# Retention mixer, last layer: looser waits and swapped banks around the attention products, and the output projection's first half-products moved into the end of the last head

A Trainium2 kernel in raw Bass, reviewed for correctness before it was run.

## The reference

~~~python
import math
import jax, jax.numpy as jnp
from jax import lax
import numpy as np
D_MODEL = 1024
BATCH = 1
SEQ = 128
DEPTH = 2
DEC_BATCH = 1
DEC_SEQ = 1024
PAST_LEN = 128
GRID_W = 64
N_EVEN = (DEPTH + 1) // 2
N_ODD = DEPTH // 2
A_WIDTH = D_MODEL // 2
A_HEADS = 4
A_HEAD_DIM = A_WIDTH // A_HEADS
F_MIN = 1e-30
B_WIDTH = D_MODEL - A_WIDTH
HYENA_ORDER = 2
FILTER_EMB = 33
FILTER_HID = 64
SHORT_CONV = 3
DECAY_TARGET = 1e-2
FAST_DECAY = 0.3
SLOW_DECAY = 1.5
C_HEADS = 4
C_HEAD_DIM = D_MODEL // C_HEADS
ROPE_BASE = 10000.0
N_EXPERTS = 16
EXPERT_FF = 1408
CAP_FACTOR = 2
CHUNK = 64
LN_EPS = 1e-5
DN_ALPHA = (2 * DEPTH) ** 0.25
DN_BETA = (8 * DEPTH) ** -0.25
EVEN_IN = 5 * A_WIDTH + 3 * B_WIDTH
ODD_IN = 4 * D_MODEL
F32 = jnp.float32
kernel_name = 'hgrn2_hyena_retention_ecmoe_diffusion_step'
def layer_norm(x, g, b):
    xf = x.astype(F32)
    mu = jnp.mean(xf, -1, keepdims=True)
    var = jnp.mean(jnp.square(xf - mu), -1, keepdims=True)
    return ((xf - mu) * lax.rsqrt(var + LN_EPS) * g.astype(F32) + b.astype(F32)).astype(x.dtype)
def modulation(cond, w, b):
    m = jax.nn.silu(cond) @ w + b
    return jnp.split(m[..., None, :], 6, axis=-1)
def chunk_scan(q, k, v, log_f, s0):
    bn, L, H, _ = q.shape
    n = L // CHUNK
    def blocks(t):
        return t.astype(F32).reshape(bn, n, CHUNK, H, t.shape[-1]).transpose(1, 0, 3, 2, 4)
    qc, kc, vc, gc = blocks(q), blocks(k), blocks(v), blocks(log_f)
    mask = jnp.tril(jnp.ones((CHUNK, CHUNK), dtype=bool))[:, :, None]
    scalar = log_f.shape[-1] == 1
    def step(S, inp):
        qb, kb, vb, gb = inp
        b = jnp.cumsum(gb, axis=-2)
        inter = jnp.einsum('bhtd,bhde->bhte', qb * jnp.exp(b), S)
        diff = b[..., :, None, :] - b[..., None, :, :]
        rel = jnp.where(mask, jnp.exp(jnp.minimum(diff, 0.0)), 0.0)
        if scalar:
            att = jnp.einsum('bhtd,bhsd->bhts', qb, kb) * rel[..., 0]
        else:
            att = jnp.einsum('bhtd,bhsd,bhtsd->bhts', qb, kb, rel)
        intra = jnp.einsum('bhts,bhse->bhte', att, vb)
        b_end = b[..., -1:, :]
        S = S * jnp.swapaxes(jnp.exp(b_end), -1, -2) + jnp.einsum('bhsd,bhse->bhde', kb * jnp.exp(b_end - b), vb)
        return S, inter + intra
    s_fin, o = lax.scan(step, s0.astype(F32), (qc, kc, vc, gc))
    o = o.transpose(1, 0, 3, 2, 4).reshape(bn, L, H, v.shape[-1])
    return o, s_fin
def bidir_scan(q, k_f, k_b, v, lf_f, lf_b, s0):
    o_f, s_f = chunk_scan(q, k_f, v, lf_f, s0[:, 0])
    rev = lambda t: jnp.flip(t, axis=1)
    o_b, s_b = chunk_scan(rev(q), rev(k_b), rev(v), rev(lf_b), s0[:, 1])
    return o_f + rev(o_b), jnp.stack([s_f, s_b], axis=1)
def short_conv(x, w, b):
    L = x.shape[1]
    pad = SHORT_CONV // 2
    xp = jnp.pad(x, ((0, 0), (pad, pad), (0, 0)))
    return sum(xp[:, j:j + L] * w[j] for j in range(SHORT_CONV)) + b
def hyena_filters(L, w1, b1, w2, b2, w3, freq):
    t = jnp.linspace(0.0, 1.0, L, dtype=F32)[:, None]
    bands = (FILTER_EMB - 1) // 2
    ang = (2.0 * math.pi / L) * jnp.arange(L, dtype=F32)[:, None] * jnp.linspace(1e-4, bands - 1, bands, dtype=F32)[None, :]
    z = jnp.concatenate([t, jnp.cos(ang), -jnp.sin(ang)], axis=-1)
    f = freq.astype(F32)
    hdn = jnp.sin(f[0] * (z @ w1.astype(F32) + b1.astype(F32)))
    hdn = jnp.sin(f[1] * (hdn @ w2.astype(F32) + b2.astype(F32)))
    filt = (hdn @ w3.astype(F32)).reshape(L, HYENA_ORDER, 2, B_WIDTH)
    deltas = jnp.abs(jnp.linspace(math.log(DECAY_TARGET) / SLOW_DECAY, math.log(DECAY_TARGET) / FAST_DECAY, B_WIDTH, dtype=F32))
    return filt * jnp.exp(-t * deltas)[:, None, None, :]
def bidir_long_conv(u, h_fwd, h_bwd, d):
    L = u.shape[1]
    k = jnp.concatenate([h_fwd, jnp.zeros_like(h_fwd[:1]), jnp.flip(h_bwd[1:], axis=0)], axis=0)
    y = jnp.fft.irfft(jnp.fft.rfft(u, n=2 * L, axis=1) * jnp.fft.rfft(k, axis=0)[None], n=2 * L, axis=1)[:, :L]
    return y + u * d
def hyena(v, gates, filt, d):
    z = v
    for o in range(HYENA_ORDER):
        z = gates[o] * bidir_long_conv(z, filt[:, o, 0], filt[:, o, 1], d[o].astype(F32))
    return z
def rope_2d(x):
    L = x.shape[1]
    n_rows = L // GRID_W
    rows = jnp.repeat(jnp.arange(n_rows), GRID_W)
    cols = jnp.tile(jnp.arange(GRID_W), n_rows)
    half = C_HEAD_DIM // 2
    quarter = half // 2
    inv = ROPE_BASE ** (-jnp.arange(quarter, dtype=F32) / quarter)
    def rot(xa, pos):
        a = pos.astype(F32)[:, None] * inv
        cos, sin = jnp.cos(a)[None, :, None, :], jnp.sin(a)[None, :, None, :]
        x1, x2 = xa[..., :quarter], xa[..., quarter:]
        return jnp.concatenate([x1 * cos - x2 * sin, x1 * sin + x2 * cos], axis=-1)
    xf = x.astype(F32)
    return jnp.concatenate([rot(xf[..., :half], rows), rot(xf[..., half:], cols)], axis=-1).astype(x.dtype)
def ec_moe(h, router, w1, w3, w2):
    bn, N, _ = h.shape
    cap = CAP_FACTOR * N // N_EXPERTS
    aff = jax.nn.softmax(jnp.einsum('bnd,de->ben', h, router).astype(F32), axis=1)
    gate, idx = lax.top_k(aff, cap)
    bidx = jnp.arange(bn)[:, None, None]
    xs = h[bidx, idx]
    hid = jax.nn.silu(jnp.einsum('becd,edf->becf', xs, w1)) * jnp.einsum('becd,edf->becf', xs, w3)
    out = jnp.einsum('becf,efd->becd', hid, w2) * gate[..., None].astype(h.dtype)
    return jnp.zeros_like(h).at[bidx, idx].add(out)
def even_mixer(u, s0, w_in, w_out, lb, norm_w, conv_w, conv_b, fw1, fb1, fw2, fb2, fw3, freq, fbias):
    bn, L, _ = u.shape
    proj = u @ w_in
    q, i, zf, zb, g = jnp.split(proj[..., :5 * A_WIDTH], 5, axis=-1)
    hv, hx1, hx2 = jnp.split(short_conv(proj[..., 5 * A_WIDTH:], conv_w, conv_b).astype(F32), 3, axis=-1)
    heads = lambda t: t.reshape(bn, L, A_HEADS, A_HEAD_DIM)
    def forget(z, lbd):
        z = z.astype(F32)
        f = lbd + (1.0 - lbd) * jax.nn.sigmoid(z)
        log_f = jnp.log(jnp.maximum(f, F_MIN))
        return heads(log_f), heads((1.0 - lbd) * jax.nn.sigmoid(-z))
    lf_f, k_f = forget(zf, lb[0])
    lf_b, k_b = forget(zb, lb[1])
    o, s_new = bidir_scan(heads(jax.nn.silu(q.astype(F32))), k_f, k_b, heads(i), lf_f, lf_b, s0)
    o = o * lax.rsqrt(jnp.mean(o * o, -1, keepdims=True) + LN_EPS) * norm_w.astype(F32).reshape(A_HEADS, A_HEAD_DIM)
    y_a = o.reshape(bn, L, A_WIDTH) * jax.nn.silu(g.astype(F32))
    filt = hyena_filters(L, fw1, fb1, fw2, fb2, fw3, freq)
    y_b = hyena(hv, (hx1, hx2), filt, fbias)
    y = jnp.concatenate([y_a, y_b], axis=-1).astype(u.dtype) @ w_out
    return y, s_new
def retention_mixer(u, s0, latent, w_in, w_out, decay_logit):
    bn, L, _ = u.shape
    q, k, v, g = jnp.split(u @ w_in, 4, axis=-1)
    heads = lambda t: t.reshape(bn, L, C_HEADS, C_HEAD_DIM)
    q, k, v = heads(q), heads(k) * (C_HEAD_DIM ** -0.5), heads(v)
    if latent:
        q, k = rope_2d(q), rope_2d(k)
    log_gamma = jax.nn.log_sigmoid(decay_logit.astype(F32))
    lf = lambda d: jnp.broadcast_to(log_gamma[d][None, None, :, None], (bn, L, C_HEADS, 1))
    o, s_new = bidir_scan(q, k, k, v, lf(0), lf(1), s0)
    mu = jnp.mean(o, -1, keepdims=True)
    var = jnp.mean(jnp.square(o - mu), -1, keepdims=True)
    o = (o - mu) * lax.rsqrt(var + LN_EPS)
    y = (o.reshape(bn, L, D_MODEL) * jax.nn.silu(g.astype(F32))).astype(u.dtype) @ w_out
    return y, s_new
def setup_inputs(seed: int = 0) -> dict:
    key = jax.random.key(seed)
    ks = iter(jax.random.split(key, 40))
    def nrm(shape, scale=1.0):
        return jax.random.normal(next(ks), shape, F32) * scale
    even_cols = jnp.concatenate([jnp.ones(A_WIDTH), jnp.full(A_WIDTH, DN_BETA), jnp.ones(3 * A_WIDTH),
                                 jnp.full(B_WIDTH, DN_BETA), jnp.ones(2 * B_WIDTH)]).astype(F32)
    odd_cols = jnp.concatenate([jnp.ones(2 * D_MODEL), jnp.full(D_MODEL, DN_BETA), jnp.ones(D_MODEL)]).astype(F32)
    ret_init = jnp.log(2.0 ** (5.0 + jnp.arange(C_HEADS, dtype=F32)) - 1.0)
    return {
        'x_prompt': nrm((BATCH, SEQ, D_MODEL)),
        'x_sample': nrm((DEC_BATCH, DEC_SEQ, D_MODEL)),
        'state_hgrn': nrm((DEC_BATCH, N_EVEN, 2, A_HEADS, A_HEAD_DIM, A_HEAD_DIM), 0.5),
        'state_ret': nrm((DEC_BATCH, N_ODD, 2, C_HEADS, C_HEAD_DIM, C_HEAD_DIM), 0.3),
        'c': nrm((DEC_BATCH, D_MODEL)),
        'c_ctx': nrm((D_MODEL,)),
        'ada_w': nrm((DEPTH, D_MODEL, 6 * D_MODEL), D_MODEL ** -0.5),
        'ada_b': nrm((DEPTH, 6 * D_MODEL), 0.02),
        'ln_g': 1.0 + nrm((DEPTH, 2, D_MODEL), 0.02),
        'ln_b': nrm((DEPTH, 2, D_MODEL), 0.02),
        'even_w_in': nrm((N_EVEN, D_MODEL, EVEN_IN), D_MODEL ** -0.5) * even_cols,
        'even_w_out': nrm((N_EVEN, D_MODEL, D_MODEL), DN_BETA * D_MODEL ** -0.5),
        'hgrn_lb': nrm((N_EVEN, 2, A_WIDTH), 0.5),
        'hgrn_norm_w': 1.0 + nrm((N_EVEN, A_WIDTH), 0.02),
        'hyena_conv_w': nrm((N_EVEN, SHORT_CONV, 3 * B_WIDTH), SHORT_CONV ** -0.5),
        'hyena_conv_b': nrm((N_EVEN, 3 * B_WIDTH), 0.02),
        'hyena_w1': nrm((N_EVEN, FILTER_EMB, FILTER_HID), FILTER_EMB ** -0.5),
        'hyena_b1': nrm((N_EVEN, FILTER_HID), 0.02),
        'hyena_w2': nrm((N_EVEN, FILTER_HID, FILTER_HID), FILTER_HID ** -0.5),
        'hyena_b2': nrm((N_EVEN, FILTER_HID), 0.02),
        'hyena_w3': nrm((N_EVEN, FILTER_HID, HYENA_ORDER * 2 * B_WIDTH), 0.1 * FILTER_HID ** -0.5),
        'hyena_freq': 1.0 + nrm((N_EVEN, 2, FILTER_HID), 0.02),
        'hyena_bias': nrm((N_EVEN, HYENA_ORDER, B_WIDTH)),
        'odd_w_in': nrm((N_ODD, D_MODEL, ODD_IN), D_MODEL ** -0.5) * odd_cols,
        'odd_w_out': nrm((N_ODD, D_MODEL, D_MODEL), DN_BETA * D_MODEL ** -0.5),
        'ret_decay': ret_init + nrm((N_ODD, 2, C_HEADS), 0.1),
        'moe_router': nrm((DEPTH, D_MODEL, N_EXPERTS), D_MODEL ** -0.5),
        'moe_w1': nrm((DEPTH, N_EXPERTS, D_MODEL, EXPERT_FF), D_MODEL ** -0.5),
        'moe_w3': nrm((DEPTH, N_EXPERTS, D_MODEL, EXPERT_FF), D_MODEL ** -0.5),
        'moe_w2': nrm((DEPTH, N_EXPERTS, EXPERT_FF, D_MODEL), DN_BETA * EXPERT_FF ** -0.5),
    }
def reference(x_prompt, x_sample, state_hgrn, state_ret, c, c_ctx, ada_w, ada_b, ln_g, ln_b,
              even_w_in, even_w_out, hgrn_lb, hgrn_norm_w, hyena_conv_w, hyena_conv_b,
              hyena_w1, hyena_b1, hyena_w2, hyena_b2, hyena_w3, hyena_freq, hyena_bias,
              odd_w_in, odd_w_out, ret_decay, moe_router, moe_w1, moe_w3, moe_w2):
    lb_soft = jax.nn.softmax(hgrn_lb.astype(F32), axis=0)
    lb_all = jnp.cumsum(lb_soft, axis=0) - lb_soft[0]
    def trunk(h, cond, latent, hgrn_cache, ret_cache):
        bn = h.shape[0]
        hgrn_states, ret_states = [], []
        for l in range(DEPTH):
            j = l // 2
            sh1, sc1, g1, sh2, sc2, g2 = modulation(cond, ada_w[l], ada_b[l])
            u = h * (1.0 + sc1) + sh1
            if l % 2 == 0:
                s0 = hgrn_cache[:, j] if latent else jnp.zeros((bn, 2, A_HEADS, A_HEAD_DIM, A_HEAD_DIM), F32)
                mix, s_new = even_mixer(u, s0, even_w_in[j], even_w_out[j], lb_all[j], hgrn_norm_w[j],
                                        hyena_conv_w[j], hyena_conv_b[j], hyena_w1[j], hyena_b1[j],
                                        hyena_w2[j], hyena_b2[j], hyena_w3[j], hyena_freq[j], hyena_bias[j])
                hgrn_states.append(s_new)
            else:
                s0 = ret_cache[:, j] if latent else jnp.zeros((bn, 2, C_HEADS, C_HEAD_DIM, C_HEAD_DIM), F32)
                mix, s_new = retention_mixer(u, s0, latent, odd_w_in[j], odd_w_out[j], ret_decay[j])
                ret_states.append(s_new)
            h = layer_norm(DN_ALPHA * h + g1 * mix, ln_g[l, 0], ln_b[l, 0])
            u = h * (1.0 + sc2) + sh2
            h = layer_norm(DN_ALPHA * h + g2 * ec_moe(u, moe_router[l], moe_w1[l], moe_w3[l], moe_w2[l]),
                           ln_g[l, 1], ln_b[l, 1])
        return h, hgrn_states, ret_states
    y_prompt, hs_p, rs_p = trunk(x_prompt, c_ctx, False, None, None)
    new_state_hgrn = jnp.stack(hs_p, axis=1).astype(x_prompt.dtype)
    new_state_ret = jnp.stack(rs_p, axis=1).astype(x_prompt.dtype)
    y_sample, _, _ = trunk(x_sample, c, True, state_hgrn, state_ret)
    return (y_prompt, y_sample, new_state_hgrn, new_state_ret)
_drawn_inputs = setup_inputs
def setup_inputs(seed=0):
    import zlib
    import numpy as np
    out = dict(_drawn_inputs(seed))
    spreads = {}
    factors = {'state_hgrn': 21.393,
     'state_ret': 3.368,
     'hgrn_norm_w': 25.674,
     'hyena_freq': 4.26,
     'hyena_conv_b': 4.633,
     'hyena_b2': 4.973}
    for name, (base, spread) in spreads.items():
        noise = np.random.default_rng([zlib.crc32(name.encode()), seed]).standard_normal(out[name].shape)
        drawn = base * np.exp(spread * noise) if base else spread * noise
        out[name] = __import__('jax').numpy.asarray(drawn.astype(out[name].dtype))
    for name, factor in factors.items():
        out[name] = (out[name] * factor).astype(out[name].dtype)
    return out
~~~

## The kernel before

This version passed the check below.

Parts that the change does not touch are left out, as marked.

~~~python
import math
from contextlib import ExitStack
import numpy as np
import concourse.bass as bass
from concourse import mybir
F32 = mybir.dt.float32
U32 = mybir.dt.uint32
BF16 = mybir.dt.bfloat16
ALU = mybir.AluOpType
ACT = mybir.ActivationFunctionType
AX = mybir.AxisListType
P = 128
D = 1024
KD = D // P
L_LAT, L_CTX = 1024, 128
NL = L_LAT // P
NT = NL + L_CTX // P
TOK = NT * P
DEPTH = 2
ALPHA = (2 * DEPTH) ** 0.25
EPS = 1e-5
A_H = 4
C_H, C_HD = 4, 256
AW = 512
E_N, FF = 16, 1408
KF = FF // P
CAP_L, CAP_C = 2 * L_LAT // E_N, 2 * L_CTX // E_N
SLOTS = CAP_L + CAP_C
BIG = float(1.5 * 2 ** 23)
NCH = 3 * P
# ... lines 31 to 66 left out
UNITS = [("C", 0), ("B", 0), ("A", 0), ("A", 2), ("C", 1), ("B", 1), ("A", 1), ("A", 3), ("ctx", 0)]
OUT_BANK = (6, 0, 2, 6)
# ... lines 69 to 116 left out
CONST = shape_constants()
def build(nc, I, O):
    ctx = ExitStack()
    with ctx:
        indirect = [[ctx.enter_context(nc.semaphore(f"{n}_l{l}")) for n in ("rows_in0", "rows_in1", "rows_adding")]
                    for l in range(DEPTH)]
        taken, pool = {}, []
        def sem(name):
            if name not in taken:
                if len(taken) == len(pool):
                    pool.append(ctx.enter_context(nc.semaphore(name)))
# ... lines 128 to 132 left out
        WORDS = 53100
        arena = ctx.enter_context(nc.sbuf_tensor("arena", [P, WORDS], F32))
        PS = ctx.enter_context(nc.psum_tensor("PS", [P, 8, 512], F32))
        modD = nc.dram_tensor("mod_rows", (DEPTH, 2, 6 * D), F32, kind="Internal").ap()
        hD = nc.dram_tensor("h_rows", (TOK, D), F32, kind="Internal").ap()
        mD = nc.dram_tensor("mid_rows", (TOK, D), F32, kind="Internal").ap()
        yD = nc.dram_tensor("expert_sum", (TOK, D), F32, kind="Internal").ap()
        yT_D = nc.dram_tensor("mixed_rows", (6, P, TOK), F32, kind="Internal").ap()
        specD = nc.dram_tensor("filter_spectra", (4, 9, P, 2, 256), F32, kind="Internal").ap()
# ... lines 142 to 161 left out
        FREE = top
# ... lines 163 to 247 left out
        class ModulationBeside(Modulation):
            FIRST, EVERY, EARLY = 20, 12, 4
# ... lines 250 to 354 left out
        U_TURNS = {(12, 1, 1): (0, 1), (13, 0, 1): (2,), (13, 1, 1): (3,), (14, 0, 1): (4,), (14, 1, 1): (5,),
                   (15, 0, 0): (6,), (15, 0, 1): (7,), (15, 1, 0): (8,)}
        U_EVACS = {12: (0, 1, 2), 13: (3, 4), 14: (5, 6)}
        FOLDED, UP_DOWN, TAPS = 512 + L_CTX, (slice(0, 64), slice(64, P)), (0, 1, 2, 3, 4, 6, 5, 7)
# ... lines 359 to 691 left out
        PT = 18
        NJ = 14
        N_DIAG, N_LEV, N_TK, N_U, N_O, N_YT = 0, 1, 8, 10, 12, 13
        AHEAD = {0: (0,), 1: (1,), 2: (2,), 3: (3,), 4: (4,), 5: (5,), 6: (6,), 7: (7, 8), 9: (9, 10),
# ... lines 696 to 704 left out
        EARLY = {N_DIAG: (0, 1), N_LEV: (2,), N_LEV + 1: (3,), N_LEV + 2: (4,), N_LEV + 3: (5,), N_LEV + 4: (6,),
                 N_U + 1: (7, 8), N_O: (9, 10), N_YT: (11,)}
        class Hgrn:
            def __init__(s, uT, yT, a, b, c, hyena):
# ... lines 709 to 719 left out
                T = {0: level(0)}
# ... lines 721 to 813 left out
            def pe(s, pe):
                for i in range(PT):
                    s.project(pe, 0, i)
                for h in range(A_H):
                    K, Q = s.K[h % 2], s.Q[h % 2]
# ... lines 819 to 821 left out
                    for c in range(NT):
                        cs = slice(c * P, c * P + P)
                        m = pe.matmul(s.tile(N_DIAG, c), s.ksum[:, cs], s.q[:, cs])
                    m.then_inc(s.full, 1)
                    s.pe_ahead(pe, h, N_DIAG)
                    for l in range(7):
# ... lines 828 to 834 left out
                        for c in range(NT):
                            cs = slice(c * P, c * P + P)
                            m = pe.matmul(s.tile(n, c), s.G[l % 2][:, cs], halves(Q[:, 0, cs], Q[:, 1, cs], hs))
# ... lines 838 to 840 left out
                    for d in range(2):
                        pe.wait_ge(s.kept, 8 * h + 7 + d)
                        for c in range(NT):
                            m = pe.transpose(s.tile(N_TK + d, c), K[:, d, c * P:c * P + P], ident)
                        m.then_inc(s.full, 1)
                    s.pe_ahead(pe, h, N_TK + 1)
                    for d in range(2):
                        pe.wait_ge(s.tkev, 2 * h + d + 1)
                        for c in range(NT):
                            m = pe.matmul(s.tile(N_U + d, c), s.ks[d][:, c, :], s.v[h % 2][:, c, :])
# ... lines 851 to 855 left out
                    for c in range(NT):
                        out = s.tile(N_O, c)
# ... lines 858 to 863 left out
                    for b in range(3):
                        pe.wait_ge(s.yok, 3 * h + b + 1)
                        for c in range(3 * b, 3 * b + 3):
                            m = pe.transpose(s.tile(N_YT, c), s.o[:, c, :], ident)
# ... lines 868 to 968 left out
            def dve(s, dve, ch):
                s.begin(dve, ch, 0)
                dve.wait_ge(s.cld, 32)
                for h in range(A_H):
                    K, Q = s.K[h % 2], s.Q[h % 2]
# ... lines 974 to 997 left out
                    for d in range(2):
                        dve.wait_ge(s.full, NJ * h + N_U + d + 1)
                        order = range(NL - 1) if d == 0 else range(NL - 1, 0, -1)
                        for c in order:
                            nxt = c + 1 if d == 0 else c - 1
                            ch.link(dve.scalar_tensor_tensor(s.S[d][:, nxt, :], s.S[d][:, c, :], s.T[7][:, d, c:c + 1],
                                                             s.tile(N_U + d, c), ALU.mult, ALU.add))
                        dve.tensor_copy(s.S[d][:, NL, :], s.tile(N_U + d, NL)).then_inc(s.sok, 1)
# ... lines 1006 to 1016 left out
                    for c in range(NT):
                        m = dve.scalar_tensor_tensor(s.o[:, c, :], s.tile(N_O, c), s.ss[:, 1, c:c + 1], g[:, c, :],
# ... lines 1019 to 1021 left out
        FOLDS = {5: (0,), 6: (1,), 7: (2,), 9: (3, 4), 10: (5,)}
        TIMES = [(1, 2), (257, 2), (2, 4), (0, 4), (512, 2), (768, 2), (513, 4), (515, 4)]
        class HyenaIn:
            PAIRED = (2, 4, 6, 8)
            P1, P6, P5, P7, P2, P3, P4 = range(1, 8)
            ADDED, SUM_LOW, LOW, HIGH_FIRST, LOW_SECOND = 5, 1, 2, 4, 5
# ... lines 1028 to 1107 left out
            def pe_pair(s, pe, n):
# ... lines 1109 to 1119 left out
                if n:
                    pe.wait_ge(s.ds, s.ADDED * (n - 1) + s.SUM_LOW)
                s.product(pe, s.bank(n, 0), w11, s.u11, True)
                if n:
# ... lines 1124 to 1127 left out
                if n:
                    pe.wait_ge(s.ds, s.ADDED * (n - 1) + s.HIGH_FIRST)
                s.product(pe, s.bank(n, 2), s.S1, T1, True)
                if n:
                    pe.wait_ge(s.ds, s.ADDED * (n - 1) + s.LOW_SECOND)
                pe.wait_ge(s.us, 3)
                pe.wait_ge(s.ws, 4 * n + 4)
# ... lines 1135 to 1137 left out
                s.product(pe, s.bank(n, 0), w12, s.u21, False)
                pe.wait_ge(s.ds, s.ADDED * n + 3)
                s.product(pe, s.bank(n, 2), s.S4, s.u22, False)
                pe.wait_ge(s.us, 4)
                s.product(pe, s.bank(n, 3), w22, T4, False)
                s.turn(pe, 2 * n + 1)
            def pe(s, pe):
# ... lines 1145 to 1149 left out
                pe.wait_ge(s.ce, 4)
                pe.wait_ge(s.ds, s.ADDED * 3 + s.HIGH_FIRST)
                for c in range(10, 12):
                    for n in range(3):
# ... lines 1154 to 1159 left out
            def act(s, act, ch):
                for n in range(4):
                    c = 2 + 2 * n
                    act.wait_ge(s.pf, 7 * n + s.P1)
                    if n:
                        act.wait_ge(s.ds, s.ADDED * (n - 1) + s.SUM_LOW)
                    act.copy(s.first, s.bank(n, 0)).then_inc(s.fc, 1)
                    act.wait_ge(s.cf, n + 1)
# ... lines 1168 to 1253 left out
            def convolve(s, dve, ch, c):
# ... lines 1255 to 1257 left out
                elif c < 10:
                    n = c // 2 - 1
                    dve.wait_ge(s.xe, n + 1)
                    dve.wait_ge(s.ce, n + 1)
                    dve.wait_ge(s.ds, s.ADDED * n + 5)
                else:
                    dve.wait_ge(s.evac, 3 * (c - 9))
# ... lines 1265 to 1305 left out
        class HyenaSplit:
            PAIRS = (0, 2, 1, 3)
# ... lines 1308 to 1350 left out
            def sync(s, sp):
# ... lines 1352 to 1362 left out
                sp.wait_ge(s.ye, 10)
                sp.dma_start(at(s.wts[0], 4, D), w[0]).then_inc(s.wo[0], 16)
                sp.wait_ge(s.av, 16)
                sp.wait_ge(s.cx, 8)
                sp.dma_start(at(s.wts[1], 4, D), w[1]).then_inc(s.wo[1], 16)
                for n in range(2):
                    sp.wait_ge(s.wo[n], 16)
            def pe_forward(s, pe, r, lo, hi):
                cs = slice(r % 2 * 256, r % 2 * 256 + 256)
# ... lines 1372 to 1463 left out
            def pe(s, pe):
# ... lines 1465 to 1482 left out
                s.pe_out_ctx(pe)
                pe.wait_ge(s.wo[0], 16)
                pe.wait_ge(s.oe, 2)
                for n in range(2):
# ... lines 1487 to 1532 left out
            def dve_pair(s, dve, r, i, last):
# ... lines 1534 to 1546 left out
                H = s.H[:, t:t + 5:4]
# ... lines 1548 to 1554 left out
            def dve_ctx(s, dve, ch, r, last):
                ps, G = s.unit(8, r), s.GX[r % 2]
                A, B = s.tmp[1], s.X[:, 0]
# ... lines 1558 to 1570 left out
            def dve_inverse(s, dve, ch, r, j, last=None):
                n, cs = 5 * r + j, slice(r % 2 * 256, r % 2 * 256 + 256)
                ps = PS[:, 6 + n % 2, :].rearrange("p (q c) -> p q c", q=2)
                A, B = s.tmp[0], s.X[:, 1]
# ... lines 1575 to 1634 left out
            def pool(s, pool):
                for r in range(4):
                    GA, GC, GB = s.GA[r % 2], s.GC[r % 2], s.GB[r % 2]
                    if r >= 2:
                        pool.wait_ge(s.yf, 5 * (r - 1))
                    for i, t in enumerate(s.PAIRS):
                        n = 4 * r + i
                        R, B = s.R[n % 2], s.pb[n % 2]
# ... lines 1643 to 1656 left out
        RING = 4
        ORDER = list(range(NT))
        HALF = L_LAT // 2
        LOW = 32 + E_N
        class Tail:
            MERGE = 4 + 7 + 7 * 10 + 2
# ... lines 1663 to 1765 left out
            def merge(s, pool):
# ... lines 1767 to 1807 left out
                    x, y = s.merged[i % 2], s.merged[(i + 1) % 2]
                    exchange(pairs(x, 0), pairs(x, 1), pairs(y, 0), pairs(y, 1), cut)
                ordered()
                v = s.merged[1]
                ts(v[:, 0, :], v[:, 0, :], 2.0 ** -63, 2.0 ** -64, ALU.mult, ALU.mult)
                ts(v[:, 1, :], v[:, 1, :], 2.0 ** 34, None, ALU.mult)
                assert n[0] == s.MERGE
            def products(s, pe, i, n, lo, hi):
                t = ORDER[i]
                for k in range(lo, hi):
                    m = pe.matmul(PS[:, i % 2 * 2 + n, :], s.yT[:, k, t * P:(t + 1) * P],
                                  s.W[k // 4][:, k % 4, n * 512:(n + 1) * 512], start=k == 0, stop=k == KD - 1)
                return m
            def project(s, pe, i, n):
                if i >= 2:
                    pe.wait_ge(s.ge, 2 * (i - 2) + n + 1)
                last = n and i == NT - 1
                cut = 5 if n and i and not last else 4
                if i or s.l:
                    s.products(pe, i, n, 0, cut)
                if n and i:
                    s.quarters(pe, i - 1)
                if last:
                    s.products(pe, i, n, cut, 6)
                    s.logits(pe, i - 1)
                    cut = 6
                s.products(pe, i, n, cut, KD).then_inc(s.mf, 1)
            def turn(s, pe, i):
                if i:
                    pe.wait_ge(s.ua, i)
                    pe.wait_ge(s.ud, i)
                    pe.wait_ge(s.ltc, i)
                for k in range(KD):
                    if k == 0:
                        pe.wait_ge(s.na, i + 1)
                    if k == 4:
                        pe.wait_ge(s.nd, i + 1)
# ... lines 1845 to 1867 left out
            def turn_aff(s, pe, i):
                if i >= 6:
                    pe.wait_ge(s.ae, i - 4)
                pe.wait_ge(s.afo, i + 1)
                pe.transpose(PS[0:E_N, 7, 256 + i % 2 * P:256 + i % 2 * P + P], s.aff[:, ORDER[i], :], ident).then_inc(s.af, 1)
# ... lines 1873 to 1884 left out
            def pe(s, pe):
                s.project(pe, 0, 0)
                s.project(pe, 0, 1)
                for i in range(1, NT):
                    s.project(pe, i, 0)
                    s.turn(pe, i - 1)
                    if i == 5:
                        s.turn_low(pe)
                    elif i >= 6:
                        s.turn_aff(pe, i - 2)
                    s.project(pe, i, 1)
# ... lines 1896 to 1914 left out
                if beside:
                    beside.rows_half(pe, 1)
                    pe.wait_ge(s.ae, NT - 3)
                    beside.rows_half(pe, 2)
                    beside.rows_half(pe, 3)
# ... lines 1920 to 1994 left out
            def dve_aff(s, dve, ch, i):
                t = ORDER[i]
                dve.wait_ge(s.af, i - 2)
                ch.link(dve.tensor_copy(s.affT[:, t * P:(t + 1) * P], PS[0:E_N, 7, 256 + i % 2 * P:256 + i % 2 * P + P]))
                dve.engine_nop().then_inc(s.ae, 1)
            def dve_low(s, dve, ch):
                dve.wait_ge(s.af, 1)
                ch.link(dve.tensor_copy(s.low, PS[0:LOW, 7, 0:256]))
                dve.engine_nop().then_inc(s.ae, 1)
            def rounds(s, dve, ch, w, val, ind, lo, hi, count=16):
                for r in range(lo, hi):
# ... lines 2006 to 2094 left out
        class Experts:
            def __init__(s, l, pick, base, g2, xsc, res_ctx, yc, beside, preload):
                s.l, s.beside, s.preload = l, beside, preload
                s.idx, s.gate, s.hot_t = pick
# ... lines 2099 to 2341 left out
        class MoeEnd:
            TILES = [NL] + list(range(NL))
            def __init__(s, l, base, lnrows, yc, scattered):
                s.l, s.yc, s.scattered = l, yc, scattered
                s.y = [at(base + b * D, D) for b in range(NL)]
# ... lines 2347 to 2358 left out
            def load(s, sp, i):
                t = s.TILES[i]
                sp.dma_start(s.source(i), yD[t * P:(t + 1) * P, :]).then_inc(s.yl[i - 1], 16)
            def sync(s, sp):
                sp.wait_ge(s.scattered, 16 * E_N)
# ... lines 2364 to 2392 left out
            ON_POOL = (2,)
            def gains(s, n):
                return sum(1 for j in range(n) if j not in s.ON_POOL)
            def stats(s, dve, ch, i):
                st, x = s.st[i % 3], s.source(i)
                if i:
                    dve.wait_ge(s.yl[i - 1], 16)
                for n in range(2):
                    m = dve.bn_stats(st[:, 6 * n:6 * n + 6], x[:, n * 512:n * 512 + 512])
# ... lines 2402 to 2434 left out
        RET_COLS, LATE = 46128, (2, 3)
        def odd_piece(h, j):
            return I["odd_w_in"][0, :, j * D + h * 256:j * D + h * 256 + 256].rearrange("(k p) n -> p k n", p=P)
        class LayerInput:
            TILES = [NL] + list(range(NL))
            def __init__(s, l, uT, scratch, yc, cols, scattered):
                s.l, s.uT, s.scattered = l, uT, scattered
                s.st = [at(scratch + 24 * b, 24) for b in range(3)]
# ... lines 2443 to 2528 left out
        class Retention:
            ORDER = (NL, 4, 0, 5, 1, 6, 2, 7, 3)
            P1, P6, P5, P7, P2, P4, P3 = range(1, 8)
            ADDED, SUM_LOW, SUM, HIGH_SECOND, HIGH_FIRST, LOW_SECOND = 5, 1, 2, 3, 4, 5
            def __init__(s, uT, yT, base, wts, ring, feed):
                s.uT, s.yT, s.wts, s.feed = uT, yT, wts, feed
                s.W = ring
# ... lines 2536 to 2587 left out
            def keys_set(s, h):
                return max(2 * h - 1, 0)
            def gates_set(s, h):
                return 2 * h
            def wait_product(s, eng, m, q):
# ... lines 2593 to 2612 left out
            def sync(s, sp):
# ... lines 2614 to 2629 left out
                for h in range(C_H):
                    if h == C_H - 1:
                        s.wait_set(sp, s.gates_set(h))
                        sp.wait_ge(s.sy, 16 * (C_H - 1))
                        s.load_rows(sp, 0)
                    for i, d in enumerate((1, 0)):
                        sp.wait_ge(s.ub, h * 32 + (16 if d == 1 else 32))
                        src = s.Sf[1] if d == 1 else s.Sf[0]
                        for a in range(2):
# ... lines 2639 to 2642 left out
                    if h + 1 < C_H:
                        s.sync_next(sp, h + 1)
                sp.wait_ge(s.yl, 32)
                sp.wait_ge(s.wo, 32)
                sp.wait_ge(s.st, 64 * C_H)
                s.feed.wait_stored(sp)
            def sync_next(s, sp, h):
# ... lines 2650 to 2656 left out
                s.load_piece(sp, h + 1, 1)
                s.wait_product(sp, 4 * s.gates_set(h) + 3, s.P6)
                s.load_state(sp, h, 1)
                s.wait_set(sp, s.gates_set(h))
                s.load_piece(sp, h + 1, 2)
                s.load_piece(sp, h + 1, 0)
            def load_rows(s, sp, a):
                sp.dma_start(s.yT[:, a:a + 3, :], yT_D[a:a + 3].rearrange("a p t -> p a t")).then_inc(s.yl, 16)
            def load_next(s, sp):
                w = I["odd_w_out"][0].rearrange("(h k p) n -> h p k n", h=2, p=P)
                for half in range(2):
                    sp.dma_start(at(s.wts[half], 4, D), w[half]).then_inc(s.wo, 16)
            def pool(s, pool):
                s.feed.pool(pool)
# ... lines 2671 to 2698 left out
            UPD, OUT = (4, 0, 1, 2), (5, 7)
# ... lines 2700 to 2728 left out
            def pe_pair(s, pe, n, p, W1, W2, T, sums, before6=None, before7=None, after6=None, after7=None):
# ... lines 2730 to 2734 left out
                if m:
                    pe.wait_ge(s.ds, s.ADDED * (m - 1) + s.SUM_LOW)
                s.product(pe, a, lo, p, W1[:, 0:4, :], True)
                if m == 0:
# ... lines 2739 to 2745 left out
                if m:
                    pe.wait_ge(s.ds, s.ADDED * (m - 1) + s.LOW_SECOND)
                pe.wait_ge(s.ws, done + n1)
                s.product(pe, c, s.S1, p, T1, True)
# ... lines 2750 to 2758 left out
                s.product(pe, a, hi, p, W1[:, 4:8, :], False)
                pe.wait_ge(s.ds, s.ADDED * m + s.SUM)
                pe.wait_ge(s.ws, done + n4)
                s.product(pe, d, hi, p + 4, T4, False)
                pe.wait_ge(s.ds, s.ADDED * m + s.HIGH_SECOND)
                s.product(pe, c, s.S4, p, W2[:, 4:8, :], False)
            def turn(s, pe, h, i):
# ... lines 2766 to 2774 left out
            def pe_keys(s, pe, h):
# ... lines 2776 to 2783 left out
                if h:
                    s.turn_y(pe, h - 1, NT - 2)
                    s.turn_y(pe, h - 1, NT - 1)
                    pe.wait_ge(s.ub, 32 * h)
                    pe.wait_ge(s.oe, NT * h)
                else:
# ... lines 2790 to 2804 left out
            def pe_gates(s, pe, h):
                n = s.gates_set(h)
                W1, W2 = s.gates_weights(pe, h)
                s.rows_by(pe, PS[:, 7, 0:256], NL, W1).then_inc(s.vf, 1)
# ... lines 2809 to 2816 left out
                        else:
                            pe.wait_ge(s.ve, NT + 5 * (h - 1) + p)
                    s.pe_pair(pe, n, p, W1, W2, s.gate_T, (1, 2, 4, 3), low_read)
            def late_gates(s, pe):
                for i, t in enumerate(LATE):
                    if i == 0:
                        pe.wait_ge(s.pe_, 1)
                    s.rows_by(pe, PS[:, (7, 3)[i], 0:256], t, s.W[1]).then_inc(s.gf, 1)
                    s.turn(pe, 0, NT - 2 + i)
            def pe(s, pe):
                s.first_rows(pe)
                for h in range(C_H):
                    s.pe_keys(pe, h)
                    if h:
                        s.pe_gates(pe, h)
                    else:
                        s.late_gates(pe)
                    pe.wait_ge(s.pe_, (h + 1) * NT)
                    pe.wait_ge(s.ds, s.ADDED * 4 * (s.gates_set(h) + 1))
                    pe.wait_ge(s.ve, NT + 5 * h)
                    pe.wait_ge(s.te, (h + 1) * NT)
                    for t in range(NT):
                        n = h * NT + t
                        if n >= 2:
                            pe.wait_ge(s.ae, n - 1)
                        for a in range(2):
                            m = pe.matmul(PS[:, 4 + n % 2, 0:P], s.kT[:, a, t * P:(t + 1) * P], s.qT[:, a, t * P:(t + 1) * P],
                                          start=a == 0, stop=a == 1)
                        m.then_inc(s.af, 1)
                    pe.wait_ge(s.gv, NT + 5 * h)
                    pe.wait_ge(s.ae, (h + 1) * NT)
                    u = 0
                    def update(d, c):
                        nonlocal u
                        for a in range(2):
                            if h * 32 + u >= 4:
                                pe.wait_ge(s.ub, h * 32 + u - 3)
                            pe.matmul(PS[:, s.UPD[u % 4], 0:256], s.k[d][:, c, a * P:(a + 1) * P], s.v[:, c, :],
                                      start=True, stop=True).then_inc(s.uf, 1)
                            u += 1
                    for c in range(NL - 1, 0, -1):
                        update(1, c)
                    update(1, NL)
                    update(0, 0)
                    for c in range(NT):
                        n = h * NT + c
                        if n >= 2:
                            pe.wait_ge(s.oe, n - 1)
                        out = PS[:, s.OUT[n % 2], 0:256]
                        m = pe.matmul(out, s.attn[:, c, :], s.v[:, c, :], start=True, stop=c == NL)
                        if c < NL:
                            pe.wait_ge(s.ub, h * 32 + 16 + 2 * c)
                            if c == 0:
                                pe.wait_ge(s.qok, h + 1)
                            sl = slice(c * P, (c + 1) * P)
                            for a in range(2):
                                pe.matmul(out, s.qd[1][:, a, sl], s.Sb[:, c, a, :], start=False, stop=False)
                            for a in range(2):
                                m = pe.matmul(out, s.qd[0][:, a, sl], s.Sf[c % 2][:, a, :], start=False, stop=a == 1)
                        m.then_inc(s.of, 1)
                        if c < NL - 2:
                            update(0, c + 1)
                        elif c == NL - 2:
                            update(0, NL)
                        if c and (c < NT - 1 or h == C_H - 1):
                            s.turn_y(pe, h, c - 1)
                    if h == C_H - 1:
                        s.turn_y(pe, h, NT - 1)
            def y_bank(s, h, c):
                return 2 if c == NT - 1 and h < C_H - 1 else 3
            def turn_y(s, pe, h, c):
                n, bank = h * NT + c, s.y_bank(h, c)
                pe.wait_ge(s.yo, n + 1)
                if n and bank == 3:
                    pe.wait_ge(s.yv, n)
                for a in range(2):
                    m = pe.transpose(PS[:, bank, a * P:(a + 1) * P], s.rp[n % 2][:, a * P:(a + 1) * P], ident)
                m.then_inc(s.yf, 1)
            def act_log_decay(s, act, k):
                if k == 0:
                    act.wait_ge(s.cl, 80)
                    act.activation(s.lg, s.lg, ACT.Exp, scale=-1.0).then_inc(s.lgx, 1)
                elif k == 1:
                    act.wait_ge(s.lgq, 1)
                    act.activation(s.lg, s.lg, ACT.Ln).then_inc(s.lgx, 1)
                else:
                    act.wait_ge(s.lgq, 2)
                    act.activation(s.gstep, s.gstep, ACT.Exp).then_inc(s.lgx, 1)
            def act_decay(s, act, h, n):
                act.wait_ge(s.dreq, 2 * h + n + 1)
                if n == 0:
                    gr, cd, dm = s.gr[h % 2], s.cd[:, 2 * (h % 2):2 * (h % 2) + 2], s.dm[h % 2]
                    act.activation(gr, gr, ACT.Exp)
                    act.activation(cd, cd, ACT.Exp)
                    act.activation(dm, dm, ACT.Exp).then_inc(s.dok, 1)
                else:
                    act.activation(s.dt, s.dt, ACT.Exp).then_inc(s.dok, 1)
            def act_first(s, act):
# ... lines 2915 to 2941 left out
                act.activation(s.g[:, 0:LATE[0], :], s.g[:, 0:LATE[0], :], ACT.Silu)
                act.activation(s.g[:, LATE[-1] + 1:NT, :], s.g[:, LATE[-1] + 1:NT, :], ACT.Silu).then_inc(s.gv, NT - len(LATE))
            def act_turn(s, act, h, i):
                n, t = h * NT + i, s.ORDER[i]
                act.wait_ge(s.tf, n + 1)
                if n == 0:
                    s.feed.wait_stored(act)
                act.copy(s.qT[:, :, t * P:(t + 1) * P], PS[:, 2, 0:256].rearrange("p (a b) -> p a b", a=2))
                act.copy(s.kT[:, :, t * P:(t + 1) * P],
                         PS[:, 2, 256:512].rearrange("p (a b) -> p a b", a=2)).then_inc(s.te, 1)
            def act_keys(s, act, h):
# ... lines 2953 to 2955 left out
                for p in range(4):
                    m = 4 * n + p
                    s.wait_product(act, m, s.P1)
                    if m:
                        act.wait_ge(s.ds, s.ADDED * (m - 1) + s.SUM_LOW)
                    act.copy(s.first, s.banks(m)[0]).then_inc(s.fc, 1)
                    if p:
# ... lines 2963 to 2966 left out
            def act_gates(s, act, h):
                n = s.gates_set(h)
                act.wait_ge(s.vf, NT + h)
                act.wait_ge(s.uf, h * 32)
# ... lines 2971 to 2973 left out
                act.wait_ge(s.gf, NT + h)
                act.activation(s.g[:, NL, :], PS[:, 3, 0:256], ACT.Silu).then_inc(s.gv, 1)
                s.act_turn(act, h, NT - 1)
                for p in range(4):
# ... lines 2978 to 2981 left out
                    act.copy(s.v[:, p, :], s.banks(m)[0]).then_inc(s.ve, 1)
                    act.wait_ge(s.ds, s.ADDED * m + s.LOW_SECOND)
                    both = s.g[:, p:p + 5:4, :]
                    act.activation(both, both, ACT.Silu).then_inc(s.gv, 1)
                    if h + 1 < C_H and p < 2:
                        s.act_decay(act, h + 1, p)
            def act_late(s, act):
                for i, t in enumerate(LATE):
                    act.wait_ge(s.gf, NT - len(LATE) + i + 1)
                    act.activation(s.g[:, t, :], PS[:, (7, 3)[i], 0:256], ACT.Silu).then_inc(s.gv, 1)
                    s.act_turn(act, 0, NT - 2 + i)
            def act(s, act, ch):
# ... lines 2994 to 3006 left out
            def act_y(s, act, h, c):
# ... lines 3008 to 3013 left out
                if c == 0 and h == C_H - 1:
                    s.wait_set(act, s.gates_set(h))
                rows = s.rows if h < C_H - 1 else s.yT[:, 2 * h:2 * h + 2, :]
                act.copy(rows[:, :, c * P:(c + 1) * P],
# ... lines 3018 to 3025 left out
            def dve_decay(s, dve, ch, h, part):
                lg = [s.lg[:, d * C_H + h:d * C_H + h + 1] for d in range(2)]
                dm = s.dm[h % 2]
                if part == 0:
# ... lines 3030 to 3032 left out
                    dve.tensor_tensor(s.dt, s.dist[:, 2, :], lg[1].to_broadcast((P, P)), ALU.mult)
                    dve.tensor_tensor(dm, s.dist[:, 0, :], lg[0].to_broadcast((P, P)), ALU.mult).then_inc(s.dreq, 1)
                elif part == 1:
                    dve.wait_ge(s.dok, 2 * h + 1)
# ... lines 3037 to 3087 left out
            def add_high(s, dve, m, low, out):
                s.wait_product(dve, m, s.P4)
                dve.tensor_tensor(out, low, s.banks(m)[3], ALU.add).then_inc(s.ds, 1)
                dve.wait_ge(s.ds, s.ADDED * m + s.HIGH_FIRST)
            def add_low(s, dve, m, low):
                s.wait_product(dve, m, s.P3)
                dve.tensor_tensor(low, low, s.banks(m)[2], ALU.add).then_inc(s.ds, 1)
                dve.wait_ge(s.ds, s.ADDED * m + s.LOW_SECOND)
            def rotate(s, dve, ch, h, i, q, k):
                n, t = h * NT + i, s.ORDER[i]
# ... lines 3098 to 3138 left out
            def dve_gates(s, dve, ch, h):
                for p in range(4):
                    m = 4 * s.gates_set(h) + p
                    first, low, both = s.v[:, p + 4, :], s.g[:, p, :], s.g[:, p + 4, :]
                    s.add_first(dve, m, first, low, both, both)
                    s.add_high(dve, m, low, first)
                    s.add_low(dve, m, low)
                    if h + 1 < C_H and p < 3:
                        s.dve_decay(dve, ch, h + 1, p)
            def query_decays(s, eng, h):
                s.wait_set(eng, s.keys_set(h))
                eng.wait_ge(s.te, (h + 1) * NT)
                for d in range(2):
                    gr = s.gr[h % 2][:, d:d + 1, :].to_broadcast((P, NL, P))
                    for a in range(2):
                        m = eng.tensor_tensor(s.qd[d][:, a, :].rearrange("p (c t) -> p c t", t=P),
                                              s.qT[:, a, 0:L_LAT].rearrange("p (c t) -> p c t", t=P), gr, ALU.mult)
                m.then_inc(s.qok, 1)
            def dve(s, dve, ch):
                s.dve_first(dve, ch)
                s.token_sums(dve)
                s.dve_decay(dve, ch, 0, 2)
                for h in range(C_H):
                    gc = [s.gstep[:, d * C_H + h:d * C_H + h + 1] for d in range(2)]
                    s.dve_keys(dve, ch, h)
                    if h:
                        s.query_decays(dve, h)
                        s.dve_gates(dve, ch, h)
                    for t in range(NT):
                        dve.wait_ge(s.af, h * NT + t + 1)
                        dve.tensor_tensor(s.attn[:, t, :], PS[:, 4 + (h * NT + t) % 2, 0:P], s.dm[h % 2], ALU.mult).then_inc(s.ae, 1)
                    dve.wait_ge(s.s0, 32 * (h + 1))
                    u = h * 32
                    for c in range(NL - 1, 0, -1):
                        for a in range(2):
                            u += 1
                            dve.wait_ge(s.uf, u)
                            if c < NL - 1:
                                dve.wait_ge(s.ub, u - 2)
                            dve.scalar_tensor_tensor(s.Sb[:, c - 1, a, :], s.Sb[:, c, a, :], gc[1],
                                                     PS[:, s.UPD[(u - 1) % 4], 0:256], ALU.mult, ALU.add).then_inc(s.ub, 1)
                    for a in range(2):
                        u += 1
                        dve.wait_ge(s.uf, u)
                        dve.tensor_copy(s.Sf[1][:, a, :], PS[:, s.UPD[(u - 1) % 4], 0:256]).then_inc(s.ub, 1)
                    for c in range(NT):
                        n = h * NT + c
                        if c < NL:
                            if c == 0:
# ... lines 3188 to 3190 left out
                            for a in range(2):
                                u += 1
                                dve.wait_ge(s.uf, u)
                                U = PS[:, s.UPD[(u - 1) % 4], 0:256]
                                if c < NL - 1:
                                    if c:
                                        dve.wait_ge(s.ub, u - 2)
                                    dve.scalar_tensor_tensor(s.Sf[(c + 1) % 2][:, a, :], s.Sf[c % 2][:, a, :], gc[0],
                                                             U, ALU.mult, ALU.add).then_inc(s.ub, 1)
                                else:
                                    dve.tensor_copy(s.Sf[0][:, a, :], U).then_inc(s.ub, 1)
                        o = PS[:, s.OUT[n % 2], 0:256]
                        dve.wait_ge(s.of, n + 1)
# ... lines 3204 to 3217 left out
        hv, hx1 = at(24576, NT, 512), at(29184, NT, 512)
        h0, h1 = at(0, NT, D), at(18432, NT, D)
        uT1, yT1 = at(0, KD, TOK), at(9216, KD, TOK)
        def picks(o):
            n = E_N + 1
            return at(o, NT, E_N), (at(o + 144, n).bitcast(U32), at(o + 144 + n, n), at(o + 144 + 2 * n, 2, P))
        aff0, pick0 = picks(9216)
        aff1, pick1 = picks(27648)
        wts0, wts1 = (29184, 16384), (0, 4096)
        conv0 = HyenaSplit(hv, hx1, yT0, wts0)
        mod0 = Modulation(0, [at(b * 8192, KD, D) for b in range(2)], FREE - 2048)
        hyena0 = HyenaIn(uT0, 9216, hv, hx1, yT0, conv0)
        hgrn0 = Hgrn(uT0, yT0, 9216, 43008, 33792 + 4 * TOK, hyena0)
        blocks = [[
            Front(mod0, MixerInput(uT0, mod0), hgrn0), hgrn0, hyena0, conv0,
        ]]
        next_block()
        end_ln = at(2048, 2, D)
        end_in = [(end_ln[:, i, :], I[n][1, 1:2, :].to_broadcast((P, D))) for i, n in enumerate(("ln_g", "ln_b"))]
        first_cols = at(RET_COLS, 2, KD)
        ring = [at(RET_COLS + 16 + b * KD * 256, KD, 256) for b in range(3)]
        first_in = [(first_cols, I["ln_cols"][0, 1])] + [(ring[b], odd_piece(0, j)) for b, j in enumerate((2, 3, 0))]
        experts0 = Experts(0, pick0, 9728, 33792, 36096, 38144, 10240, ModulationBeside(1, 39168, 24576, 0), first_in)
        tail0 = Tail(0, yT0, h0, wts0, 24576, 43008, aff0, pick0, experts0, 26624, (22016, 23040))
        conv0.tail = tail0
        blocks.append([tail0, experts0])
        next_block()
        experts1 = Experts(1, pick1, 28160, 0, 11520, 13568, 36352, None, end_in)
        blocks.append([
            Retention(uT1, yT1, 18432, wts1, ring, LayerInput(1, uT1, 23040, experts0.yc, first_cols, indirect[0][2])),
            Tail(1, yT1, h1, wts1, 40320, 42368, aff1, pick1, experts1, 34304, (8192, 51800)), experts1,
            MoeEnd(1, 20480, 2048, experts1.yc, indirect[1][2]),
        ])
        nums = sorted(v.num for v in pool)
        assert nums == list(range(nums[0], nums[-1] + 1))
        for i, stages in enumerate(blocks):
            if i:
                nc.all_engine_barrier(sems_to_clear=range(nums[0], nums[-1] + 1))
                n_stage.clear()
            run_block(nc, stages, stage_end, (Tail, Experts, MoeEnd, Retention, HyenaIn, HyenaSplit), act_seq, dve_seq)
def run_block(nc, stages, stage_end, with_pool, act_seq, dve_seq):
    with nc.Block() as block:
        @block.sync
        def _(sp):
            for s in stages:
                s.sync(sp)
                stage_end(sp, "sp")
        @block.gpsimd
        def _(pool):
# ... lines 3267 to 3287 left out
OUTS = {"y_prompt": (1, L_CTX, D), "y_sample": (1, L_LAT, D),
        "new_state_hgrn": (1, 1, 2, A_H, P, P), "new_state_ret": (1, 1, 2, C_H, C_HD, C_HD)}
def hgrn_panels(w):
    w = w[0, :, :5 * AW].reshape(KD, P, 5, A_H, P)[:, :, (0, 2, 3, 1, 4)]
# ... lines 3292 to 3302 left out
def kernel(**inputs):
# ... lines 3304 to 3313 left out
    I = {n: nc.dram_tensor(n, a.shape, F32, kind="ExternalInput").ap() for n, a in arrays.items()}
    O = {n: nc.dram_tensor(n + "_out", shape, F32, kind="ExternalOutput").ap() for n, shape in OUTS.items()}
# ... lines 3316 to 3319 left out
~~~

## The change

The change keeps the tensor engine busy across two seams of the second layer. Inside each head, the first attention product goes to bank 5, in heads 1 to 3 before the last gate sums are out, and the state updates start while the last attention tile is still being scaled. At the end of the last head, the first four contraction steps of the output projection for token tile 0 run between the last output transposes, on rows 0 to 3 of `yT` and the first half of `odd_w_out`. `Tail.project` then skips those steps for both layers, since layer 0 already did the same from its convolution stage.

~~~diff
--- before.py
+++ after.py
@@ -1822,9 +1822,9 @@
                 if i >= 2:
                     pe.wait_ge(s.ge, 2 * (i - 2) + n + 1)
                 last = n and i == NT - 1
                 cut = 5 if n and i and not last else 4
-                if i or s.l:
+                if i:
                     s.products(pe, i, n, 0, cut)
                 if n and i:
                     s.quarters(pe, i - 1)
                 if last:
@@ -2831,21 +2831,21 @@
                         s.pe_gates(pe, h)
                     else:
                         s.late_gates(pe)
                     pe.wait_ge(s.pe_, (h + 1) * NT)
-                    pe.wait_ge(s.ds, s.ADDED * 4 * (s.gates_set(h) + 1))
                     pe.wait_ge(s.ve, NT + 5 * h)
                     pe.wait_ge(s.te, (h + 1) * NT)
                     for t in range(NT):
                         n = h * NT + t
-                        if n >= 2:
+                        if t >= 2:
                             pe.wait_ge(s.ae, n - 1)
+                        elif t == 1:
+                            pe.wait_ge(s.ds, s.ADDED * 4 * (s.gates_set(h) + 1))
                         for a in range(2):
-                            m = pe.matmul(PS[:, 4 + n % 2, 0:P], s.kT[:, a, t * P:(t + 1) * P], s.qT[:, a, t * P:(t + 1) * P],
+                            m = pe.matmul(PS[:, 5 - t % 2, 0:P], s.kT[:, a, t * P:(t + 1) * P], s.qT[:, a, t * P:(t + 1) * P],
                                           start=a == 0, stop=a == 1)
                         m.then_inc(s.af, 1)
-                    pe.wait_ge(s.gv, NT + 5 * h)
-                    pe.wait_ge(s.ae, (h + 1) * NT)
+                    pe.wait_ge(s.ae, h * NT + NT - 1)
                     u = 0
                     def update(d, c):
                         nonlocal u
                         for a in range(2):
@@ -2861,8 +2861,11 @@
                     for c in range(NT):
                         n = h * NT + c
                         if n >= 2:
                             pe.wait_ge(s.oe, n - 1)
+                        if c == 0:
+                            pe.wait_ge(s.gv, NT + 5 * h)
+                            pe.wait_ge(s.ae, (h + 1) * NT)
                         out = PS[:, s.OUT[n % 2], 0:256]
                         m = pe.matmul(out, s.attn[:, c, :], s.v[:, c, :], start=True, stop=c == NL)
                         if c < NL:
                             pe.wait_ge(s.ub, h * 32 + 16 + 2 * c)
@@ -2878,11 +2881,20 @@
                             update(0, c + 1)
                         elif c == NL - 2:
                             update(0, NL)
                         if c and (c < NT - 1 or h == C_H - 1):
+                            if c == NT - 1:
+                                s.first_products(pe, 0)
                             s.turn_y(pe, h, c - 1)
                     if h == C_H - 1:
+                        s.first_products(pe, 1)
                         s.turn_y(pe, h, NT - 1)
+            def first_products(s, pe, n):
+                if n == 0:
+                    pe.wait_ge(s.yl, 32)
+                    pe.wait_ge(s.wo, 16)
+                    pe.wait_ge(s.ub, 32 * C_H)
+                s.tail.products(pe, 0, n, 0, 4)
             def y_bank(s, h, c):
                 return 2 if c == NT - 1 and h < C_H - 1 else 3
             def turn_y(s, pe, h, c):
                 n, bank = h * NT + c, s.y_bank(h, c)
@@ -3165,9 +3177,9 @@
                         s.query_decays(dve, h)
                         s.dve_gates(dve, ch, h)
                     for t in range(NT):
                         dve.wait_ge(s.af, h * NT + t + 1)
-                        dve.tensor_tensor(s.attn[:, t, :], PS[:, 4 + (h * NT + t) % 2, 0:P], s.dm[h % 2], ALU.mult).then_inc(s.ae, 1)
+                        dve.tensor_tensor(s.attn[:, t, :], PS[:, 5 - t % 2, 0:P], s.dm[h % 2], ALU.mult).then_inc(s.ae, 1)
                     dve.wait_ge(s.s0, 32 * (h + 1))
                     u = h * 32
                     for c in range(NL - 1, 0, -1):
                         for a in range(2):
@@ -3241,12 +3253,14 @@
         tail0 = Tail(0, yT0, h0, wts0, 24576, 43008, aff0, pick0, experts0, 26624, (22016, 23040))
         conv0.tail = tail0
         blocks.append([tail0, experts0])
         next_block()
+        mixer1 = Retention(uT1, yT1, 18432, wts1, ring, LayerInput(1, uT1, 23040, experts0.yc, first_cols, indirect[0][2]))
         experts1 = Experts(1, pick1, 28160, 0, 11520, 13568, 36352, None, end_in)
+        tail1 = Tail(1, yT1, h1, wts1, 40320, 42368, aff1, pick1, experts1, 34304, (8192, 51800))
+        mixer1.tail = tail1
         blocks.append([
-            Retention(uT1, yT1, 18432, wts1, ring, LayerInput(1, uT1, 23040, experts0.yc, first_cols, indirect[0][2])),
-            Tail(1, yT1, h1, wts1, 40320, 42368, aff1, pick1, experts1, 34304, (8192, 51800)), experts1,
+            mixer1, tail1, experts1,
             MoeEnd(1, 20480, 2048, experts1.yc, indirect[1][2]),
         ])
         nums = sorted(v.num for v in pool)
         assert nums == list(range(nums[0], nums[-1] + 1))
~~~

## The check

The check is the build for the chip, then a run in the instruction-level simulator with its race detector on. The run must end, and the outputs must be finite and agree with the reference within bounds. The ways it can end:

A. it passes
B. a data race: two accesses to the same memory (SBUF, PSUM or DRAM) that nothing orders, a PSUM bank conflict among them
C. a semaphore race: a wait that different increments can meet, or an increment or clear that is not ordered with a wait and can change what the wait sees
D. deadlock or hang: instructions wait on each other for ever, whether the build finds the cycle, the simulator stops, or the run times out
E. NaN or inf turns up in an output or on the way
F. wrong values: finite, but they differ from the reference by more than the check allows
G. a read of memory that was never written or still holds another tile's data, or an access out of bounds
H. the build refuses the kernel: no space, an operand or instruction that the hardware rules do not allow, or a check of the builder such as low-precision accumulation
I. the chip stops the program with an error

## The review, before the run

**Output weights, the `wo` semaphore (least trusted).** `first_products` reads `s.tail.W[0]`, the tile at word 0 that `load_next` fills. `load_next` is unchanged. It issues both halves back to back, `sp.dma_start(at(s.wts[half], 4, D), w[half]).then_inc(s.wo, 16)`, with one semaphore and nothing between them.

Until now the visible wait on it was `sp.wait_ge(s.wo, 32)`, the full sum, which is unambiguous. The new wait is `pe.wait_ge(s.wo, 16)` with up to 32 on the way. It can be met by half 0's increments, by half 1's, or by a mixture such as 9 + 7.

The Trainium skill's DMA page says that DMAs through one engine are not ordered in completion. It also says that two DMAs in flight on one semaphore can satisfy a wait before the first has landed. So the count of 16 does not prove that words 0 to 4095 hold weights rather than old `uT` data.

The layer 0 counterpart avoids this: `HyenaSplit` uses `s.wo[0]` and `s.wo[1]`, and its PE waits on `s.wo[0]`. `MoeEnd` likewise uses `s.yl[i - 1]` per load. A detector that asks which increments can meet a wait should stop here, even if the simulated timing delivers half 0 first.

**Rows of `yT`.** `load_rows` moves three k-rows with +16 each. `wait_ge(s.yl, 32)` is the full sum of two loads, so rows 0 to 5 are in. Steps 0 to 3 need only those. Rows 6 and 7 come from ACT and are read after the stage boundary.

**Banks 0 and 1 for the early products.** `UPD` is (4, 0, 1, 2). Each head makes 14 + 2 + 2 + 12 + 2 = 32 updates, and DVE increments `ub` 14 + 2 + 16 = 32 times. `wait_ge(s.ub, 32 * C_H)` therefore closes every read. Output tiles use 5 and 7, and the last head's transposes use 3, so nothing else visible touches 0 and 1.

**Progress at c = 8.** DVE's last `ub` needs `update(0, NL)`, issued at c = 6, and earlier outputs. It does not need the two transposes still to come. No cycle is visible through `yl` or `wo`, though part of `sync` is not shown.

**Split accumulation.** `start=k == 0` is in the early part and `stop=k == KD - 1` in the late part. For i = 0, `cut` is 4 for both n, which matches `products(pe, 0, n, 0, 4)`. `mf` is still incremented once per half.

**Attention banks.** PE and DVE both use `5 - t % 2`. For t >= 2 the wait `ae >= n - 1` covers tile t - 2. For t = 0, the previous head's `ae` and `oe` were awaited in full. Bank 4 (t = 1) follows the moved `ds` wait. Bank 5 at t = 0 depends on `banks(m)`, which is not shown. PE has already waited for `HIGH_SECOND` of the last pair, so only the banks of the last two sums could be open. This is a moderate doubt.

**Updates before the last scale.** `ae >= h * NT + 8` covers t = 7, the last use of bank 4. Tile 8 is in bank 5, and no update goes there. Before the first output, `gv` and `ae >= (h + 1) * NT` are waited for, which protects banks 5 and 7 and `attn`. `k` is covered by the `ro` waits in `turn`, and `v` by `ve` and, for the tiles that DVE sums, the moved `ds` wait.

**Construction order.** `mixer1.tail = tail1` is set before the block is emitted. Shapes and dtypes are those of the old products.

Chances: A 11%, B 11%, C 70%, D 3%, E 1%, F 2%, G 1%, H 1%, I 0%.

Forecast: C.

## The result

The version failed with a semaphore race.

~~~text
SemaphoreRace: PE (I-17782) waits for semaphore $168 hyi_product >= 16, which can be met by SP (I-14421) (incremented it to 16) and also by SP (I-14422) (incremented it to 32): on hardware the wait may pass after either.
~~~

## The repair

A later version passed the same check. Against the failing version:

~~~diff
--- before.py
+++ after.py
@@ -2885,19 +2885,19 @@
                             if c == NT - 1:
                                 s.first_products(pe, 0)
                             s.turn_y(pe, h, c - 1)
                     if h == C_H - 1:
                         s.first_products(pe, 1)
                         s.turn_y(pe, h, NT - 1)
             def first_products(s, pe, n):
                 if n == 0:
                     pe.wait_ge(s.yl, 32)
-                    pe.wait_ge(s.wo, 16)
+                    pe.wait_ge(s.wo, 32)
                     pe.wait_ge(s.ub, 32 * C_H)
                 s.tail.products(pe, 0, n, 0, 4)
             def y_bank(s, h, c):
                 return 2 if c == NT - 1 and h < C_H - 1 else 3
             def turn_y(s, pe, h, c):
                 n, bank = h * NT + c, s.y_bank(h, c)
                 pe.wait_ge(s.yo, n + 1)
                 if n and bank == 3:
                     pe.wait_ge(s.yv, n)
~~~

## Why

The fault is one wait. `first_products`, added by the change, has the tensor engine do `pe.wait_ge(s.wo, 16)` before it reads the first half of the output weights.

`load_next` raises that semaphore twice from the sync queue: `for half in range(2)` issues `sp.dma_start(at(s.wts[half], 4, D), w[half]).then_inc(s.wo, 16)`. Nothing stands between the two transfers, so both can be in flight, and the semaphore goes from 0 to 32 without any exchange with the tensor engine.

The tool's message gives the same arithmetic. One sync instruction "incremented it to 16" and the next-numbered one "incremented it to 32". A threshold of 16 can be crossed by increments of either transfer, so it does not say which half has landed. In the simulated order the first transfer made the 16, but nothing in the program compels that.

The name `hyi_product` is no contradiction. `sem(name)` creates a semaphore only when `len(taken) == len(pool)`, so a pool entry appears to keep its first user's name after being handed out again. The mapping from $168 to `s.wo` is not printed. It follows from three things:
- `wo` at 16 is the only new tensor-engine wait at that value; the `yl` wait beside it is for 32.
- The two increments come from consecutive sync instructions, as `load_next` issues them.
- The repair changes that line alone, and the version with it passes.

Before the change, the waits on `wo` that are printed for this layer asked for the total: `sp.wait_ge(s.wo, 32)` at the end of `Retention.sync`. Layer 0 may wait for 16 because it has one semaphore per half, `pe.wait_ge(s.wo[0], 16)`.

The repair replaces the wait by `pe.wait_ge(s.wo, 32)`. The two loads add 32 in all, so the value is reached only when every increment of both has arrived, whatever their order. This cures the fault and does not merely quiet the checker: the weights that `s.tail.products(pe, 0, n, 0, 4)` reads must be in place. The price is that these products, which use only k = 0 to 3, also wait for the second half. Separate semaphores, as in `HyenaSplit`, would avoid that; not run.

The other changed lines have nothing to do with the message and stand in the passing version: the swapped attention banks `5 - t % 2`, the moved `ds`, `gv` and `ae` waits, `if i:` in `project`, and the construction of `mixer1` and `tail1`. The pass also disposes, for this check, of a cycle through the added waits. The evidence does not settle whether the moved work makes the kernel faster.

## On a chip

It could do harm on a chip. By the Trainium skill's page "DMA: Bandwidth & Descriptors", each DMA engine adds its own +1 and two transfers in flight on one semaphore can fill a count before the first has landed; nine engines done with half 0, seven of them also with half 1, already give 16 while seven shares of half 0 are missing. The products would then multiply by whatever words 0 to 4095 held before, which `uT1` also occupies, with no error raised; no chip run is shown.

## The review in hindsight

The review was right, and named both the line and the class. The deciding step was to put the new threshold beside the increments that can reach it: "The new wait is `pe.wait_ge(s.wo, 16)` with up to 32 on the way." Comparing it with layer 0's `s.wo[0]` and `s.wo[1]` showed what a sound wait for one half looks like.

One detail is too broad. The review says the count can be met "by half 0's increments, by half 1's, or by a mixture such as 9 + 7". Both transfers, as written, span 128 partitions and so use all 16 engines, and the DMA page says that a semaphore write lands only after every earlier write from the same engine. Half 1 alone therefore cannot supply 16 on the chip. The mixture can, and it is enough for the conclusion.

The doubt it kept about bank 5 at t = 0 was not borne out: those lines are unchanged in the version that passed.

## What to carry to other kernels

When work is moved earlier and its wait is lowered from a total to a part, list every increment of that semaphore that may be in flight by then. If two DMAs in flight together share it, a count equal to one DMA's share does not show that this one has landed; wait for the full sum of both, or give each its own semaphore. When code is copied from a sister stage, check that the semaphore there is shared or split in the same way.
